# A change to a kernel

A Trainium2 kernel in raw Bass. Each change is traced through the code before it is run; then its result is given, and at the end why.

## The inputs

From the reference program:

~~~python
D_MODEL = 2048
BATCH = 1
SEQ = 256
DEPTH = 2
N_MIXERS = 2
N_META = 16
BLOCK = 128
WINDOW = 128
A_HEAD_DIM = 64
A_Q_HEADS = D_MODEL // A_HEAD_DIM
A_KV_HEADS = A_Q_HEADS // 8
A_GROUP = A_Q_HEADS // A_KV_HEADS
A_WIDTH = A_Q_HEADS * A_HEAD_DIM
A_KV_WIDTH = A_KV_HEADS * A_HEAD_DIM
A_IN = 2 * A_WIDTH + 2 * A_KV_WIDTH
B_HEAD_DIM = 128
B_HEADS = D_MODEL // B_HEAD_DIM
B_WIDTH = B_HEADS * B_HEAD_DIM
B_IN = 4 * B_WIDTH
B_PAD = BLOCK - N_META
N_BUCKETS = 32
MAX_DISTANCE = 128
N_A_LAYERS = (DEPTH + 1) // 2
N_B_LAYERS = DEPTH // 2
DEEPNORM_ALPHA = (2.0 * DEPTH) ** 0.25
DEEPNORM_BETA = (8.0 * DEPTH) ** -0.25
LN_EPS = 1e-5
NEG = -1e30
kernel_name = "hybrid_swa_sink_stickbreak_deepnorm"
_drawn_inputs = setup_inputs
def setup_inputs(seed: int = 0) -> dict:
    key = jax.random.key(seed)
    ks = jax.random.split(key, 10)
    f32 = jnp.float32
    nrm = jax.random.normal
    x = nrm(ks[0], (BATCH, SEQ, D_MODEL), f32)
    meta_tokens = nrm(ks[1], (N_META, D_MODEL), f32)
    rel_bias = 0.5 * nrm(ks[2], (N_BUCKETS, A_Q_HEADS), f32)
    w_in_a = nrm(ks[3], (N_A_LAYERS, D_MODEL, A_IN), f32) * D_MODEL ** -0.5
    sinks_a = 0.5 * nrm(ks[4], (N_A_LAYERS, A_Q_HEADS), f32)
    w_out_a = nrm(ks[5], (N_A_LAYERS, A_WIDTH, D_MODEL), f32) * (A_WIDTH ** -0.5 * DEEPNORM_BETA)
    w_in_b = nrm(ks[6], (N_B_LAYERS, D_MODEL, B_IN), f32) * D_MODEL ** -0.5
    w_out_b = nrm(ks[7], (N_B_LAYERS, B_WIDTH, D_MODEL), f32) * (B_WIDTH ** -0.5 * DEEPNORM_BETA)
    ln_g = 1.0 + 0.02 * nrm(ks[8], (DEPTH, D_MODEL), f32)
    ln_b = 0.02 * nrm(ks[9], (DEPTH, D_MODEL), f32)
    return {"x": x, "meta_tokens": meta_tokens, "rel_bias": rel_bias,
            "w_in_a": w_in_a, "sinks_a": sinks_a, "w_out_a": w_out_a,
            "w_in_b": w_in_b, "w_out_b": w_out_b, "ln_g": ln_g, "ln_b": ln_b}
def setup_inputs(seed=0):
    import zlib
    import numpy as np
    out = dict(_drawn_inputs(seed))
    spreads = {}
    factors = {'rel_bias': 3.276, 'sinks_a': 35.307}
    for name, (base, spread) in spreads.items():
        noise = np.random.default_rng([zlib.crc32(name.encode()), seed]).standard_normal(out[name].shape)
        drawn = base * np.exp(spread * noise) if base else spread * noise
        out[name] = __import__('jax').numpy.asarray(drawn.astype(out[name].dtype))
    for name, factor in factors.items():
        out[name] = (out[name] * factor).astype(out[name].dtype)
    return out
~~~

## The kernel

This version passes the check below. Parts that the changes do not touch are left out, as marked.

~~~python
import numpy as np
import concourse.bass as bass
from concourse import mybir
from contextlib import ExitStack
D = 2048
META = 16
SEQ = 256
T = META + SEQ
BLK = 128
KT = D // 128
HALF = KT // 2
CW = 256
# ... lines 13 to 34 left out
P_OUT_A = P_Q0 + 2 * A_ITERS
P_B = P_OUT_A + D // CW
B_ITERS = 8
P_OUT_B = P_B + 4 * B_ITERS
N_PAIRS = P_OUT_B + D // CW
N_CHUNKS = 2 * N_PAIRS
RAW_SLOTS = 2
SPLIT_SLOTS = 4
SPINS_0 = 16
WORK = 2 * 2 * D
RW = 512
QUARTER = KT // 4
ROW_ITERS = D // RW
def trunk(nc, xT, chunks, rel_bias, sinks, onehot, tab_mask, consts, ln_cols, ln_rows, table, out):
    f32, f32r = mybir.dt.float32, mybir.dt.float32r
    ALU, ACT, AX = mybir.AluOpType, mybir.ActivationFunctionType, mybir.AxisListType
    with ExitStack() as ctx:
# ... lines 52 to 55 left out
        raw = sb("raw", [128, RAW_SLOTS, HALF, CW])
        w_hi = sb("w_hi", [128, SPLIT_SLOTS, HALF, CW], f32r)
        w_lo = sb("w_lo", [128, SPLIT_SLOTS, HALF, CW], f32r)
        h = sb("h", [128, KT, T])
        x_hi = sb("x_hi", [128, KT, T], f32r)
        x_lo = sb("x_lo", [128, KT, T], f32r)
        og_hi = sb("og_hi", [128, KT, T], f32r)
        og_lo = sb("og_lo", [128, KT, T], f32r)
# ... lines 64 to 69 left out
        ln_gb = sb("ln_gb", [128, 2, KT])
# ... lines 71 to 74 left out
        k_hi_cur, k_lo_cur = og_hi[:, KT - 1, :], og_lo[:, KT - 1, :]
# ... lines 76 to 80 left out
        def carve(sizes):
            at, views = 0, {}
            for name, shape in sizes:
                n = int(np.prod(shape))
                v = work[:, at:at + n]
# ... lines 86 to 90 left out
                at += n
            assert at <= WORK, (at, WORK)
# ... lines 93 to 101 left out
        x_flat = [x.rearrange("p a b -> p (a b)") for x in (x_hi, x_lo)]
        ahead = [[x[:, n * HALF * T:n * HALF * T + HALF * CW].rearrange("p (k c) -> p k c", c=CW) for x in x_flat]
# ... lines 104 to 108 left out
        row_gb, scaled_r, stats_row = h_flat[0:2, 0:1024], h_flat[:, 1024:2048], h_flat[0:2, 2048:2176]
        stats = small.rearrange("p a b -> p (a b)")[:, 0:2]
        bank = [ctx.enter_context(nc.psum_tensor(f"bank{n}", [128, 512], f32)) for n in range(8)]
        acc = bank[0:2]
        scores = bank[2:4]
        pt_bank, tab_bank, o_a = bank[4:6], bank[6], bank[7]
        z_bank, o_b, v_turned = bank[2:4], bank[5].rearrange("p (a b) -> p a b", b=SEQ), bank[6]
        row_acc = [bank[2 * j:2 * j + 2] for j in range(ROW_ITERS)]
        last_acc = (bank[7], bank[4])
        k_acc_0 = bank[5:7]
        v_acc = bank[2:4]
        AHEAD = {(P_B - 1, 1): ahead[0], (P_B, 0): ahead[1]}
# ... lines 121 to 128 stand in the diff
                at = SLOTS.get((P, half), at)
            return w_hi[:, at, :, :], w_lo[:, at, :, :]
        def scores_at(i, c):
            if isinstance(i, int) and i == 0 and c >= 2:
                return bank[4 + c]
            return (bank[2], bank[3], bank[6], bank[2])[c]
        v_acc_0 = (bank[4], bank[7])
        spin_bank = bank[7]
        raw_loaded = [sem(f"raw_loaded{s}") for s in range(RAW_SLOTS)]
        hi_ready, lo_ready, half_used = sem("hi_ready"), sem("lo_ready"), sem("half_used")
        tile_full = [sem("tile_full0"), sem("tile_full1")]
        tile_free = [sem("tile_free0"), sem("tile_free1")]
# ... lines 141 to 165 left out
        quarter_used = sem("quarter_used")
# ... lines 167 to 178 left out
        kv_raw = raw.rearrange("p s k c -> p (s k c)").rearrange("p (k s c) -> p k s c", s=2, c=CW)
# ... lines 180 to 182 left out
        def kv_views(n):
            if n < len(KV_PARTS):
                lo, hi = KV_PARTS[n]
                return [(kv_raw[:, k, :, :],) + tuple(w[:, 0:2, k, :] for w in (w_hi, w_lo)) for k in range(lo, hi)]
            chunk, lo, hi = KV_1_PARTS[n - len(KV_PARTS)]
            return [(kv_1_raw[chunk][:, lo:hi, :], w_hi[:, chunk, lo:hi, :], w_lo[:, chunk, lo:hi, :])]
# ... lines 189 to 191 left out
        def _(sp):
            def load(n, slot):
                sp.dma_start(raw[:, slot, :, :].rearrange("p t c -> p (t c)"), chunks[n]) \
# ... lines 195 to 215 left out
            def store(j, c, ready, count):
                sp.wait_ge(ready, count)
                sp.dma_start(out[j * 128:(j + 1) * 128, c * 512:(c + 1) * 512],
                             f["r"][:, j, c * 512:(c + 1) * 512]).then_inc(stored, 16)
            for c in range(4):
                store(0, c, out_ready, c + 1)
            store(1, 2, out_ready, 5)
            store(1, 0, act_out, 1)
            store(1, 3, out_ready, 6)
            store(1, 1, act_out, 2)
            sp.wait_ge(stored, 16 * 8)
        @block.tensor
# ... lines 228 to 237 stand in the diff
                    for u, k in order:
                        kt = half * HALF + k
                        if early and (half, u, k) == (0, 1, 0):
                            early()
                        if late and (half, u, k) == (1, 0, 4):
                            late()
                        if kt == 0 and not banks:
                            pe.wait_ge(tile_free[u], P if free_at is None else free_at)
                        if x_from and u == 0 and kt in x_from[1]:
                            pe.wait_ge(x_from[0], x_from[1].index(kt) + 1)
                        whi, wlo = hi_part[:, k, :], lo_part[:, k, :]
                        part = slice(u * 128, u * 128 + 128)
                        if token_major:
                            o = acc[u][:, 0:CW]
                            terms = ((m_hi[:, kt, part], whi), (m_lo[:, kt, part], whi),
                                     (m_hi[:, kt, part], wlo))
                        else:
                            o = (banks or acc)[u][:, 0:cols.stop - cols.start]
                            terms = ((whi[:, part], m_hi[:, kt, cols]), (whi[:, part], m_lo[:, kt, cols]),
                                     (wlo[:, part], m_hi[:, kt, cols]))
                        for n, (l, r) in enumerate(terms):
                            last = mm(o, l, r, start=(kt == 0 and n == 0), stop=(kt == KT - 1 and n == 2))
                        if half == 0 and (u, k) == order[-1]:
                            last.then_inc(half_used, 1)
                        if kt == KT - 1:
                            last.then_inc(tile_full[u], 1)
                    if half == 0 and between:
                        between()
            ALL, SEQ_COLS = slice(0, T), slice(META, T)
# ... lines 267 to 270 left out
            def first_terms(chunk, u, k):
                kt = k + HALF * (chunk // 2)
                o = (acc, v_acc)[chunk % 2][u][:, 0:T]
                whi, wlo = (w[:, chunk, k, u * 128:u * 128 + 128] for w in (w_hi, w_lo))
                mm(o, whi, x_hi[:, kt, :], start=(kt == 0), stop=False)
                mm(o, whi, x_lo[:, kt, :], start=False, stop=False)
                return mm(o, wlo, x_hi[:, kt, :], start=False, stop=(kt == KT - 1))
# ... lines 278 to 280 left out
            def term_by_term(k):
                tiles = [(o[u][:, 0:T], w_hi[:, c, k, u * 128:u * 128 + 128], w_lo[:, c, k, u * 128:u * 128 + 128])
# ... lines 283 to 289 left out
                for o, whi, _ in tiles:
                    mm(o, whi, x_hi[:, k, :], start=(k == 0), stop=False)
                pe.wait_ge(x_lo_ready, part + 1)
                for o, whi, _ in tiles:
                    mm(o, whi, x_lo[:, k, :], start=False, stop=False)
                pe.wait_ge(kv_lo, k + 1)
                for o, _, wlo in tiles:
                    mm(o, wlo, x_hi[:, k, :], start=False, stop=False)
# ... lines 298 to 305 left out
            last.then_inc(half_used, 1)
            for k in range(HALF):
# ... lines 308 to 310 left out
                for u in range(2):
                    last = first_terms(2, u, k)
                    if k == HALF - 1:
                        last.then_inc(tile_full[u], 1)
            for u in range(2):
                for k in range(HALF):
# ... lines 317 to 319 left out
                    if (u, k) == (0, 0):
                        last.then_inc(half_used, 1)
                last.then_inc(tile_full[u], 1)
# ... lines 323 to 340 left out
            project(P_Q0, x_hi, x_lo, ALL, between=values_a, free_at=P_K + 1)
            def scores_of(i, u):
# ... lines 343 to 345 left out
                banks = [scores_at(i, 2 * u + h2) for h2 in range(2)]
                if not (isinstance(i, int) and i == 0):
                    pe.wait_ge(scores_read, 2 * (4 * i + u))
                elif u:
                    pe.wait_ge(tab_ready, 2)
                for rows, (lo, n), q_cut in ((128, (0, 272), slice(0, 128)), (128, (272, 144), slice(128, 256)),
                                             (16, (416, 16), slice(256, 272))):
                    for step, (q, k) in enumerate(((q_hi, k_hi_cur), (q_hi, k_lo_cur), (q_lo, k_hi_cur))):
                        for h2 in range(2):
                            part = slice(64 * h2, 64 * h2 + 64)
                            m = mm(banks[h2][0:rows, lo:lo + n], q[part, u, q_cut], k[part, 0:n],
# ... lines 357 to 359 left out
            def turn_a(i, pair):
                n = 2 * i + pair
                for b in range(2):
# ... lines 363 to 365 left out
                    if b == 0 and not (isinstance(n, int) and n == 0):
# ... lines 367 to 375 left out
            def value_a(i, pair):
# ... lines 377 to 379 left out
                if not (isinstance(n, int) and n == 0):
                    pe.wait_ge(o_read, n)
                pe.wait_ge(pt_copied, 2 * (n + 1))
                for step in range(3):
                    for b in range(2):
                        cols = slice(64 * b, 64 * b + 64)
                        x, o = a["pt"][:, b, :], o_a[cols, 0:T]
                        n, l, r = ((T, a["V_cur"][:, 0, cols], x[:, 0:PT_K1]),
                                   (144, a["V_cur"][:, 1, cols], x[:, PT_K1:PT_K2]),
                                   (16, a["VL_cur"][:, cols], x[:, PT_K2:SW]))[step]
# ... lines 390 to 392 left out
            project(P_Q0 + 1, x_hi, x_lo, ALL, early=lambda: scores_of(0, 0),
                    between=lambda: scores_of(0, 1))
            def body_a(i, last):
                Pg = P_Q0 + 2 * i
                project(Pg, x_hi, x_lo, ALL, between=lambda: turn_a(i - 1, 0))
# ... lines 398 to 401 left out
                project(Pg + 1, x_hi, x_lo, ALL, between=lambda: value_a(i - 1, 1))
# ... lines 403 to 410 left out
            project(P_OUT_A, og_hi, og_lo, ALL, x_from=(og_lo_ready, list(range(KT))), between=last_heads,
# ... lines 412 to 415 left out
            project(P_OUT_A + 1, og_hi, og_lo, ALL, between=shift_mean)
            with pe.Fori(1, 3) as j:
                for p in range(2):
                    project(P_OUT_A + 2 * j + p, og_hi, og_lo, ALL)
            project(P_B - 2, og_hi, og_lo, ALL)
# ... lines 421 to 428 left out
            project(P_B - 1, og_hi, og_lo, ALL)
            pe.wait_ge(c_summed, KT - 1)
            on_tokens(token_mean, ln["c_sum"], first=True)
            pe.wait_ge(tile_free[1], P_B)
            on_tokens(token_mean, h[:, KT - 1, :], last=True).then_inc(mean_ready, 1)
            pe.wait_ge(sq_summed, KT - 1)
            on_tokens(token_sq, ln["sq_sum"], first=True)
            pe.wait_ge(sq_ready, KT)
            on_tokens(token_sq, ln["sq"][:, 1, :], last=True).then_inc(mean_ready, 1)
            for n, rows in enumerate((ln["c_sum"], h[:, KT - 1, :])):
# ... lines 439 to 449 left out
            def scores_b(i):
                for u in range(2):
                    pe.wait_ge(tile_free[u], P_B + 4 * i + 2)
# ... lines 453 to 480 left out
            def turn_values(i):
                for u in range(2):
                    pe.wait_ge(tile_free[u], P_B + 4 * i + 3)
# ... lines 484 to 499 left out
            def queries_and_keys_0():
                for half in range(2):
                    for k in range(HALF):
                        kt = half * HALF + k
                        tiles = []
                        for pair in range(2):
                            hi_part, lo_part = split_views(P_B + pair, half)
                            cols, banks = ((SEQ_COLS, acc), (ALL, k_acc_0))[pair]
                            for u in range(2):
                                part = slice(u * 128, u * 128 + 128)
                                tiles.append((banks[u][:, 0:cols.stop - cols.start], hi_part[:, k, part],
                                              lo_part[:, k, part], x_hi[:, kt, cols], x_lo[:, kt, cols]))
                        if k == 0:
                            pe.wait_ge(lo_ready, 2 * (P_B + 1) + half - 3)
                        if kt == 0:
                            for u in range(2):
                                pe.wait_ge(tile_free[u], P_B)
                            pe.wait_ge(pt_copied, PT_A)
                            pe.wait_ge(x_hi_ready, X_A + 1)
                            for o, whi, wlo, xh, _ in tiles:
                                mm(o, whi, xh, start=True, stop=False)
                                mm(o, wlo, xh, start=False, stop=False)
                        pe.wait_ge(x_lo_ready, X_A + kt + 1)
                        for n, (o, whi, wlo, xh, xl) in enumerate(tiles):
                            if kt:
                                mm(o, whi, xh, start=False, stop=False)
                            last = mm(o, whi, xl, start=False, stop=False)
                            if kt:
                                last = mm(o, wlo, xh, start=False, stop=(kt == KT - 1))
                            if kt == KT - 1:
                                last.then_inc(tile_full[n % 2], 1)
                            if kt == HALF - 1 and n % 2:
                                last.then_inc(half_used, 1)
                            elif kt < HALF - 1 and n == 1:
                                last.then_inc(first_step, 1)
            def body_b(i):
                P = P_B + 4 * i
# ... lines 537 to 550 stand in the diff
                body_b(i)
            def residual_rows():
                pe.wait_ge(h_offset, KT)
                pe.wait_ge(o_read, O_A + KT)
                pe.wait_ge(pt_copied, PT_A + 2 * B_ITERS)
                for n in range(8):
                    j, tg = n // 4, n % 4
                    if n >= 6:
                        pe.wait_ge(r_ready, n - 5)
                    for q in range(4):
                        m = nc.tensor.transpose(bank[2 + n % 6][:, q * 128:(q + 1) * 128],
                                                h[:, 4 * tg + q, META + 128 * j:META + 128 * (j + 1)], ident[:])
                    m.then_inc(ht_ready, 1)
                pe.wait_ge(og_lo_ready, O_A + KT)
# ... lines 565 to 571 stand in the diff
                    for n, (m, w) in enumerate(terms):
                        last = mm(o[:, 0:cols.stop - cols.start], m[:, kt, part], w,
                                  start=(kt == 0 and n == 0), stop=(kt == KT - 1 and n == 2))
                return last
            def quarter_arrived(j, c):
                pe.wait_ge(lo_ready, 2 * P_OUT_B + 4 * j + c - 3)
            pe.wait_ge(og_lo_ready, O_A + HALF)
            for j in range(ROW_ITERS - 1):
                if j == 1:
                    pe.wait_ge(r_ready, 8)
                for c in range(4):
                    quarter_arrived(j, c)
                    for u in range(2):
                        if j == 0 and c == 0:
                            pe.wait_ge(tile_free[u], P_OUT_B)
                        last = row_quarter(row_acc[j][u], u, c, slice(0, RW))
                        if c == 3:
                            last.then_inc(tile_full[u], 1)
                        elif u == 1:
# ... lines 591 to 593 left out
            for c in range(4):
                quarter_arrived(ROW_ITERS - 1, c)
                last = row_quarter(row_acc[ROW_ITERS - 1][0], 0, c, slice(0, RW))
# ... lines 597 to 600 left out
                    last = row_quarter(last_acc[n], 1, c, slice(n * CW, (n + 1) * CW))
                last.then_inc(last_full, 1)
            pe.wait_ge(r_ready, 8)
            for c in range(2):
                pe.wait_ge(r_scaled, c + 1)
                mm(bank[2 + c][:], ident[:], scaled_r[:, c * 512:(c + 1) * 512], start=True, stop=False)
            pe.wait_ge(tile_free[0], P_OUT_B + 3)
            pe.wait_ge(stats_ready, 2)
            nc.tensor.transpose(acc[0][0:2, 0:128], stats, ident[:]).then_inc(stats_turned, 1)
            pe.wait_ge(row_gb_loaded, 16)
            pe.wait_ge(stats_copied, 1)
            for c in range(2):
# ... lines 613 to 620 stand in the diff
            if isinstance(P, int) and (P, half) in FREE:
                eng.wait_ge(*FREE[P, half])
            else:
                eng.wait_ge(half_used if half == 0 else tile_full[1], P - 1)
        def step_done(eng, n):
            if 2 * n >= HALF:
                eng.wait_ge(*((first_step, 2 * n - HALF + 3) if 2 * n < 2 * HALF - 2 else (half_used, P_B + 1)))
        @block.scalar
        def _(act):
            A = nc.scalar.activation
# ... lines 631 to 640 stand in the diff
                A(dst, src[u][:, cols], ACT.Copy, scale=scale).then_inc(tile_free[u], 1)
            def x_part(n):
                act.wait_ge(x_loaded[n], 16)
                cut = slice(*X_PARTS[n])
                A(x_hi[:, cut, :], h[:, cut, :], ACT.Copy).then_inc(x_hi_ready, 1)
            def guess_rstd(y, v, ready, at, done):
                act.wait_ge(ready, at)
                A(y, v, ACT.Ln).then_inc(rs_guess, 1)
                act.wait_ge(rs_guess, done + 1)
                A(y, y, ACT.Exp, scale=-0.5).then_inc(rs_guess, 1)
            def kv_part_hi(n):
                if n == 0:
                    return
                act.wait_ge(kv_loaded[n], 16)
                for r, h_part, _ in kv_views(n):
                    A(h_part, r, ACT.Copy).then_inc(kv_hi, 1)
# ... lines 657 to 660 left out
            split_hi(2, 0)
            for u in range(2):
                evac(P_K, u, a["kT"][:, u, :], slice(0, T))
            split_hi(2, 1)
            for u in range(2):
                evac(P_V, u, a["gate"][:, u, :], slice(0, T))
            split_hi(3, 0)
            act.wait_ge(setup_loaded, 16 * 5)
            flat = setup["consts"].rearrange("p a b -> p (a b)")
            for dst, lo, n in ((ident_r, 0, 128), (mask_r, 128, 256 + 2 * META), (neg_upper_r, 512, 128),
                               (neg_ones_r, 640, 128)):
                A(dst[:], flat[:, lo:lo + n], ACT.Copy).then_inc(consts_ready, 1)
            for u in range(2):
                act.wait_ge(vt_ready, u + 1)
                A(a["V"][:, :, u * 128:(u + 1) * 128],
                  pt_bank[u][:, 0:256].rearrange("p (a b) -> p a b", b=128), ACT.Copy).then_inc(v_copied, 1)
                A(a["VL"][0:16, u * 128:(u + 1) * 128], pt_bank[u][0:16, 256:384], ACT.Copy).then_inc(v_copied, 1)
            split_hi(3, 1)
            def queries(P, i, us=range(2)):
                if not (isinstance(i, int) and i == 0):
# ... lines 681 to 683 left out
            def queries_hi(i):
                act.wait_ge(tile_free[1], P_Q0 + 1 if isinstance(i, int) and i == 0 else P_Q0 + 2 * i)
                A(q_hi, a["q"], ACT.Copy).then_inc(q_hi_ready, 1)
            queries(P_Q0, 0)
            queries_hi(0)
            split_hi(4, 0)
            split_hi(4, 1)
            def exps(i, cs=range(4)):
                act.wait_ge(shift_step, 2 * (i + 1))
                for c in cs:
                    for s, (lo, n, rows) in enumerate(((0, 272, 128), (272, 144, 128), (416, 16, 16))):
                        col = 4 * s + c
                        t = a["t"][0:rows, c, lo:lo + n]
                        A(t, t, ACT.Exp, bias=neg_max[0:rows, col:col + 1],
                          accum_out=row_sum[0:rows, col:col + 1]).then_inc(probs_exp, 1)
                if 3 in cs:
                    A(sink_exp, sink_shift, ACT.Exp).then_inc(probs_exp, 1)
            def copies(i, pair):
                n = 2 * i + pair
                if not (isinstance(n, int) and n == 0):
                    act.wait_ge(pv_done, 2 * n)
                for b in range(2):
                    act.wait_ge(pt_ready, 2 * n + b + 1)
                    A(a["pt"][:, b, :], pt_bank[b][:, 0:SW], ACT.Copy).then_inc(pt_copied, 1)
            def gate_tanh(P, i):
                for u in range(2):
                    act.wait_ge(tile_full[u], P + 1)
                    if not (isinstance(i, int) and i == 0):
                        act.wait_ge(o_read, 2 * i)
                    A(a["gate"][:, u, :], acc[u][:, 0:T], ACT.Tanh, scale=0.5).then_inc(gate_exp, 1)
            def gated_hi(i, pair):
                act.wait_ge(o_read, 2 * i + pair + 1)
                A(og_hi[:, 2 * i + pair, :], a["og"], ACT.Copy).then_inc(og_hi_ready, 1)
            split_hi(5, 0)
# ... lines 718 to 722 left out
            split_hi(5, 1)
            def body_a(i, last):
                Pg = P_Q0 + 2 * i
                if isinstance(i, int) and i == 1:
                    copies(i - 1, 0)
                    split_hi(Pg + 2, 0)
                else:
                    split_hi(Pg + 2, 0)
# ... lines 731 to 733 left out
                split_hi(Pg + 2, 1)
                copies(i - 1, 1)
                exps(i)
                if not last:
                    split_hi(Pg + 3, 0)
                gated_hi(i - 1, 1)
                if last:
                    gate_tanh(Pg + 1, i)
                    split_hi(Pg + 3, 0)
                else:
                    queries(Pg + 1, i + 1)
                split_hi(Pg + 3, 1)
# ... lines 746 to 755 left out
            def square(t, u, ready, count):
                act.wait_ge(ready, count)
                if not (isinstance(t, int) and t + u < 2):
                    act.wait_ge(sq_summed, t + u - 1)
                A(ln["sq"][:, u, :], h[:, t + u, :], ACT.Square).then_inc(sq_ready, 1)
            split_hi(P_OUT_A + 2, 0)
            split_hi(P_OUT_A + 2, 1)
            act.wait_ge(mean_ready, 1)
            A(ln["shift"], bank[2][:, 0:T], ACT.Copy, scale=float(D // CW)).then_inc(shift_ready, 1)
            for u in range(2):
                square(0, u, c_ready, u + 1)
            for n in range(6):
                P = P_OUT_A + 1 + n
                split_hi(P + 2, 0)
                if P >= P_B - 3:
                    split_hi(P + 2, 1)
                for u in range(2):
                    square(2 + 2 * n, u, tile_free[u], P + 1)
                if P < P_B - 3:
                    split_hi(P + 2, 1)
            for half in range(2):
                split_hi(P_B + 1, half)
            for u in range(2):
                square(KT - 2, u, tile_free[u], P_B)
            guess_rstd(ln["rstd"], ln["var"], ln_step, 4, 0)
            def offset(n):
                for t in (2 * n, 2 * n + 1):
                    act.wait_ge(x_lo_ready, X_A + t + 1)
                    A(h[:, t, :], h[:, t, :], ACT.Identity, bias=ln_gb[:, 1, t:t + 1]).then_inc(h_offset, 1)
            for n in range(KT // 2):
                step_done(act, n)
# ... lines 787 to 808 stand in the diff
                        A(b["kT"][:, T:T + META], k_acc[u][:, SEQ:T], ACT.Copy)
# ... lines 810 to 820 stand in the diff
                    act.wait_ge(z_ready, 2 * i + n + 1)
                    A(w, z, ACT.Abs).then_inc(sp_abs, 1)
                for n, (z, w) in enumerate(parts):
                    act.wait_ge(sp_abs, 2 * i + n + 1)
                    A(w, w, ACT.Exp, scale=-1.0).then_inc(sp_exp, 1)
                for n, (z, w) in enumerate(parts):
                    act.wait_ge(sp_exp, 2 * i + n + 1)
                    A(w, w, ACT.Ln, bias=1.0).then_inc(sp_ln, 1)
                for u in range(2):
# ... lines 830 to 840 stand in the diff
                act.wait_ge(vtb_ready, 2 * i + 1)
# ... lines 842 to 855 stand in the diff
            body_b(0)
            with act.Fori(1, B_ITERS) as i:
                body_b(i)
            act.wait_ge(og_lo_ready, O_A + KT)
            act.dma_start(f["gb"], ln_rows.to_broadcast([128, 2, D])).then_inc(rows_loaded, 16)
            for n in range(8):
                j, tg = n // 4, n % 4
                act.wait_ge(ht_ready, n + 1)
                A(f["r"][:, j, tg * 512:(tg + 1) * 512], bank[2 + n % 6][:], ACT.Copy, scale=ALPHA) \
                    .then_inc(r_ready, 1)
            act.dma_start(row_gb, ln_rows[0, :, 0:1024]).then_inc(row_gb_loaded, 16)
            for j in range(ROW_ITERS - 1):
                for c in range(4):
                    act.wait_ge(raw_loaded[c % 2], 16 * (P_OUT_B + 2 * j + c // 2 + 1))
                    act.wait_ge(*((quarter_used, 3 * j + c + 1) if c < 3 else (tile_full[1], P_OUT_B + j + 1)))
                    A(w_hi[:, c, :, :], raw[:, c % 2, :, :], ACT.Copy).then_inc(hi_ready, 1)
            for u in range(2):
                guess_rstd(bn_mv[:, u, 2:3], bn_mv[:, u, 1:2], fin_step, 5 * u + 2, 2 * u + 2)
            act.wait_ge(stats_turned, 1)
            A(stats_row, acc[0][0:2, 0:128], ACT.Copy).then_inc(stats_copied, 1)
            act.wait_ge(fin_step, 10)
            for c in range(2):
                act.wait_ge(sums_ready, c + 1)
                A(f["r"][:, 1, c * 512:(c + 1) * 512], bank[2 + c][:], ACT.Identity, scale=bn_mv[:, 1, 2:3]) \
                    .then_inc(act_out, 1)
# ... lines 881 to 888 stand in the diff
                 .then_inc(lo_ready, 1)
            def x_rest(n):
                cut = slice(*X_PARTS[n])
                dve.wait_ge(x_hi_ready, n + 1)
                V.tensor_tensor(x_lo[:, cut, :], h[:, cut, :], x_hi[:, cut, :].bitcast(f32), ALU.subtract) \
                 .then_inc(x_lo_ready, 1)
            V.memset(small[:], 0.0).then_inc(sink_ready, 1)
            for n in range(2):
                V.memset(pt_bank[n][:, PT_M:SW], 0.0).then_inc(banks_cleared, 1)
            def kv_part_lo(n):
                dve.wait_ge(kv_loaded[n], 16)
                for m, (r, h_part, l_part) in enumerate(kv_views(n)):
# ... lines 901 to 914 left out
            split_lo(2, 0)
            split_lo(2, 1)
# ... lines 917 to 926 left out
            split_lo(3, 0)
            split_lo(3, 1)
            queries_lo(0)
            split_lo(4, 0)
# ... lines 931 to 933 left out
            def row_maxima(i):
                dve.wait_ge(bias_loaded, 80 * (i + 1))
                for c in range(4):
                    if c % 2 == 0 and not (isinstance(i, int) and i == 0):
# ... lines 938 to 968 left out
            def gated(P, i, pair):
                dve.wait_ge(pv_done, 4 * i + 2 * pair + 2)
                dve.wait_ge(tile_free[pair], P + 1)
                if pair or not (isinstance(i, int) and i == 0):
# ... lines 973 to 985 left out
            split_lo(4, 1)
            split_lo(5, 0)
            normalise(0)
            queries_lo(1)
            split_lo(5, 1)
            def body_a(i, last):
                Pg = P_Q0 + 2 * i
                split_lo(Pg + 2, 0)
# ... lines 994 to 997 left out
                split_lo(Pg + 2, 1)
                gated(Pg, i - 1, 1)
                normalise(i)
                if last:
                    gated_lo(i - 1, 1)
                    gates(Pg + 1, i)
                    split_lo(Pg + 3, 0)
                else:
                    split_lo(Pg + 3, 0)
                    gated_lo(i - 1, 1)
                split_lo(Pg + 3, 1)
# ... lines 1009 to 1017 left out
            def residual(P, u, t):
                dve.wait_ge(tile_full[u], P + 1)
# ... lines 1020 to 1034 left out
            def combined(P, u, t):
                dve.wait_ge(tile_full[u], P + 1)
                dve.wait_ge(prepared_rows, t - 1)
                V.tensor_tensor(h[:, t, :], h[:, t, :], acc[u][:, 0:T], ALU.add).then_inc(tile_free[u], 1)
            def out_a(P, t):
                if P >= P_B - 3:
                    split_lo(P + 2, 0)
                for u in range(2):
                    if u and P == P_B - 2:
                        split_lo(P_B, 1)
                    combined(P, u, t + u)
                    if u == 0 and P < P_B - 3:
                        split_lo(P + 2, 0)
                    if u and P == P_B - 3:
                        split_lo(P + 2, 1)
# ... lines 1050 to 1053 left out
                if P < P_B - 3:
                    split_lo(P + 2, 1)
# ... lines 1056 to 1063 left out
            split_lo(P_OUT_A + 2, 0)
            split_lo(P_OUT_A + 2, 1)
# ... lines 1066 to 1074 left out
            for half in range(2):
                split_lo(P_B + 1, half)
            combined(P_B - 1, 0, KT - 2)
            dve.wait_ge(tile_free[0], P_B)
            V.tensor_tensor(ln["c_sum"], ln["c_sum"], h[:, KT - 2, :], ALU.add).then_inc(c_summed, 1)
            squared(KT - 2, 0)
            combined(P_B - 1, 1, KT - 1)
            def newton(y, v, tmp, step, at):
                V.tensor_tensor(tmp, v, y, ALU.mult).then_inc(step, 1)
                dve.wait_ge(step, at + 1)
                V.scalar_tensor_tensor(tmp, tmp, -0.5, y, ALU.mult, ALU.mult).then_inc(step, 1)
                dve.wait_ge(step, at + 2)
                V.scalar_tensor_tensor(y, tmp, 1.5, y, ALU.add, ALU.mult).then_inc(step, 1)
                dve.wait_ge(step, at + 3)
# ... lines 1089 to 1105 left out
            def rest(n):
                step_done(dve, n)
                for t in (2 * n, 2 * n + 1):
                    dve.wait_ge(x_hi_ready, X_A + t + 1)
                    V.scalar_tensor_tensor(x_lo[:, t, :], h[:, t, :], ln_gb[:, 1, t:t + 1],
                                           x_hi[:, t, :].bitcast(f32), ALU.add, ALU.subtract).then_inc(x_lo_ready, 1)
            dve.wait_ge(ln_step, 4)
            dve.wait_ge(rs_guess, 2)
            newton(ln["rstd"], ln["var"], ln["tmp"], ln_step, 4)
            dve.wait_ge(mean_ready, 4)
            centre(0)
            dve.wait_ge(rstd_ready, 1)
            for n in range(KT // 2):
                scaled(n)
# ... lines 1120 to 1132 stand in the diff
                    dve.wait_ge(sp_ln, 2 * i + n + 1)
                    V.scalar_tensor_tensor(s, z, 0.0, w, ALU.max, ALU.add).then_inc(sp_ready, 1)
                for u in range(2):
                    dve.wait_ge(sp_hi_ready, 2 * i + u + 1)
                    V.tensor_tensor(sp_lo[:, B_HEADS[u]], b["sp"][:, B_HEADS[u]], sp_hi[:, B_HEADS[u]].bitcast(f32),
                                    ALU.subtract).then_inc(sp_lo_ready, 1)
                v_acc = v_acc_0 if isinstance(i, int) else acc
                for u in range(2):
                    dve.wait_ge(tile_full[u], P + 3)
                    if u:
# ... lines 1143 to 1154 stand in the diff
                     .then_inc(gateb_den, 1)
                    dve.wait_ge(gateb_den, 4 * i + 2 * u + 1)
                    V.reciprocal(b["gate"][:, u, :], b["gate"][:, u, :]).then_inc(gateb_den, 1)
# ... lines 1158 to 1166 stand in the diff
                    dve.wait_ge(og_lo_ready, O_A + 2 * i + u)
                    V.tensor_tensor(b["og"], o_b[:, u, :], b["gate"][:, u, :], ALU.mult).then_inc(o_read, 1)
                    dve.wait_ge(o_read, O_A + 2 * i + u + 1)
                    dve.wait_ge(og_hi_ready, O_A + 2 * i + u + 1)
                    V.tensor_tensor(og_lo[:, 2 * i + u, 0:SEQ], b["og"], og_hi[:, 2 * i + u, 0:SEQ].bitcast(f32),
                                    ALU.subtract).then_inc(og_lo_ready, 1)
            body_b(0)
            with dve.Fori(1, B_ITERS) as i:
                body_b(i)
            dve.wait_ge(r_ready, 8)
            def out_cols(u, j):
                r = f["r"][:, u, RW * j:RW * (j + 1)]
                dve.wait_ge(tile_full[u], P_OUT_B + j + 1)
# ... lines 1180 to 1182 left out
            for j in range(ROW_ITERS - 1):
                P = P_OUT_B + 2 * (j + 1)
                split_lo(P, 0)
                split_lo(P, 1)
                split_lo(P + 1, 0)
                for u in range(2):
                    out_cols(u, j)
                split_lo(P + 1, 1)
            def last_cols(u):
                groups = ((row_acc[ROW_ITERS - 1][0], RW),) if u == 0 else ((last_acc[0], CW), (last_acc[1], CW))
                for n, (o, width) in enumerate(groups):
                    r = f["r"][:, u, D - RW + CW * n:D - RW + CW * n + width]
# ... lines 1195 to 1239 left out
        def _(pool):
# ... lines 1241 to 1252 left out
            def stage(i, first):
# ... lines 1254 to 1263 left out
                def hankel(dst, at, rows, cols):
                    src = bass.AP(table, 4 * i * TAB + at, [[1, rows], [TAB, 4], [1, cols]])
# ... lines 1266 to 1286 left out
def backwards(ap):
    (p, n), (step, count) = ap.ap
    return bass.AP(ap.tensor, ap.offset + step * (count - 1), [[p, n], [-step, count]])
def both(ap, apart):
    (p, n), (step, count) = ap.ap
    return bass.AP(ap.tensor, ap.offset, [[p, n], [apart, 2], [step, count]])
def half_slot(P):
    if isinstance(P, int):
        return P % 2
    return P.guaranteed_mod_val % 2
def ln_gb_at(ln_gb, n, t):
    return ln_gb[:, n, t:t + 1] if isinstance(t, int) else ln_gb[:, n, bass.ds(t, 1)]
# ... lines 1299 to 1302 left out
def kernel(**inputs):
# ... lines 1304 to 1318 left out
    cols = [w_a[:, 2048:2304], w_a[:, 2304:2560], qa[:, 0:CW], qa[:, CW:2 * CW]]
    for i in range(8):
        cols.append(ga[:, i * CW:(i + 1) * CW])
        if i < 6:
            cols.append(qa[:, (i + 2) * CW:(i + 3) * CW])
    cols += [w_oa[feats][:, i * CW:(i + 1) * CW] for i in range(8)]
    for i in range(8):
        cols += [w_b[:, n * D + i * CW:n * D + (i + 1) * CW] for n in range(4)]
    halves = [c.reshape(2, HALF, 128, CW).transpose(0, 2, 1, 3) for c in cols]
# ... lines 1328 to 1330 left out
    rows = [w_ob[:, i * RW:(i + 1) * RW].reshape(4, QUARTER, 128, RW).transpose(0, 2, 1, 3) for i in range(ROW_ITERS)]
# ... lines 1332 to 1343 left out
    arrays = {
        "xT": np.concatenate([meta, x], 0).T.reshape(KT, 128, T).transpose(1, 0, 2),
# ... lines 1346 to 1351 left out
        "ln_cols": np.stack([g[0].reshape(KT, 128).T, bb[0].reshape(KT, 128).T], 1),
# ... lines 1353 to 1363 left out
~~~

## The check

Each version is built for the chip and then run in the instruction-level simulator with its race detector on. The run must end, and the outputs must be finite and agree with the reference within bounds. A version can fail by a data race, a semaphore race, a deadlock, NaN or inf, wrong values, a read of memory that it has not written, or a refusal by the build. The simulator fills memory that was never written with NaN and refuses most reads of bytes that still belong to an earlier tile.

## Change 1, to the kernel above

~~~diff
--- before.py
+++ after.py
@@ -121,8 +121,11 @@
         SLOTS = {(P_B, 1): 3, (P_B + 1, 0): 0, (P_B + 1, 1): 1}
         token_mean, token_sq = bank[3][:, 0:TOK], bank[5][:, 0:TOK]
         mean_rows, rstd_rows = bank[2][:, 0:T], bank[4][:, 0:T]
-        def split_views(P, half):
+        B_SLOTS = (2, 0, 3, 1)
+        def split_views(P, half, layer_b=False):
             at = 2 * half_slot(P) + half
+            if layer_b or isinstance(P, int) and P >= P_B + 2:
+                at = B_SLOTS[at]
             if isinstance(P, int):
                 if (P, half) in AHEAD:
                     return AHEAD[P, half]
@@ -228,10 +231,10 @@
         def _(pe):
             mm = nc.tensor.matmul
             def project(P, m_hi, m_lo, cols, x_from=None, between=None, token_major=False, late=None,
-                        banks=None, free_at=None, early=None):
+                        banks=None, free_at=None, early=None, layer_b=False):
                 for half in range(2):
                     pe.wait_ge(lo_ready, 2 * P + half - 3)
-                    hi_part, lo_part = split_views(P, half)
+                    hi_part, lo_part = split_views(P, half, layer_b)
                     order = [(u, k) for u in range(2) for k in range(HALF)]
                     if x_from and half:
                         order = [(u, k) for ks in (range(HALF - 2), range(HALF - 2, HALF)) for u in range(2) for k in ks]
@@ -537,14 +540,14 @@
                 if isinstance(i, int):
                     queries_and_keys_0()
                 else:
-                    project(P, x_hi, x_lo, SEQ_COLS)
-                    project(P + 1, x_hi, x_lo, ALL)
+                    project(P, x_hi, x_lo, SEQ_COLS, layer_b=True)
+                    project(P + 1, x_hi, x_lo, ALL, layer_b=True)
                 project(P + 2, x_hi, x_lo, ALL, between=lambda: scores_b(i),
-                        banks=v_acc_0 if isinstance(i, int) else None)
+                        banks=v_acc_0 if isinstance(i, int) else None, layer_b=True)
                 def mid():
                     tails(i)
                     turn_values(i)
-                project(P + 3, x_hi, x_lo, SEQ_COLS, between=mid)
+                project(P + 3, x_hi, x_lo, SEQ_COLS, between=mid, layer_b=True)
                 attend_b(i)
             body_b(0)
             with pe.Fori(1, B_ITERS) as i:
@@ -565,7 +568,7 @@
             def row_quarter(o, u, c, cols):
                 for k in range(QUARTER):
                     kt = QUARTER * c + k
-                    whi, wlo = (w[:, c].rearrange("p a b -> p (a b)")[:, k * RW + cols.start:k * RW + cols.stop]
+                    whi, wlo = (w[:, B_SLOTS[c]].rearrange("p a b -> p (a b)")[:, k * RW + cols.start:k * RW + cols.stop]
                                 for w in (w_hi, w_lo))
                     part = slice(u * 128, u * 128 + 128)
                     terms = ((og_hi, whi), (og_lo, whi), (og_hi, wlo))
@@ -613,8 +616,8 @@
                 mm(bank[2 + c][:], stats_row, row_gb[:, c * 512:(c + 1) * 512], start=False, stop=True) \
                     .then_inc(sums_ready, 1)
         FREE = {(P_B, 1): (tile_full[1], P_B - 2), (P_B + 1, 0): (half_used, P_B - 1),
-                (P_B + 1, 1): (tile_full[1], P_B - 1), (P_B + 2, 0): (half_used, P_B + 2),
-                (P_B + 2, 1): (tile_full[1], P_B + 2)}
+                (P_B + 1, 1): (tile_full[1], P_B - 1), (P_B + 2, 0): (half_used, P_B),
+                (P_B + 2, 1): (half_used, P_B + 2), (P_B + 3, 0): (tile_full[1], P_B + 2)}
         def wait_slot_free(eng, P, half):
             if isinstance(P, int) and (P, half) in AHEAD:
                 return
@@ -631,10 +634,10 @@
             for n, cut in enumerate(X_PARTS[:X_EARLY]):
                 act.dma_start(h[:, slice(*cut), :], xT[:, slice(*cut), :]).then_inc(x_loaded[n], 16)
             nc.scalar.preload_act_table_set("exp_and_others")
-            def split_hi(P, half):
+            def split_hi(P, half, layer_b=False):
                 act.wait_ge(raw_loaded[half], 16 * (P - 1))
                 wait_slot_free(act, P, half)
-                A(split_views(P, half)[0], raw[:, half, :, :], ACT.Copy).then_inc(hi_ready, 1)
+                A(split_views(P, half, layer_b)[0], raw[:, half, :, :], ACT.Copy).then_inc(hi_ready, 1)
             def evac(P, u, dst, cols, scale=1.0):
                 act.wait_ge(tile_full[u], P + 1)
                 src = v_acc if isinstance(P, int) and P == P_V else acc
@@ -787,22 +790,22 @@
                 for t in (2 * n, 2 * n + 1):
                     act.wait_ge(normed, t + 1)
                     A(x_hi[:, t, :], h[:, t, :], ACT.Identity, bias=ln_gb[:, 1, t:t + 1]).then_inc(x_hi_ready, 1)
-                if n == 5:
-                    split_hi(P_B + 2, 0)
-                elif n >= 2:
-                    offset(n - 2)
-            for n in (3, 6, 7):
+                if n in (2, 5):
+                    split_hi(P_B + 2, n // 3)
+                elif n > 2:
+                    offset((n - 3, n - 4)[n > 5])
+            for n in range(4, 8):
                 offset(n)
             def body_b(i):
                 P = P_B + 4 * i
                 k_acc = k_acc_0 if isinstance(i, int) else acc
                 if not isinstance(i, int):
-                    split_hi(P + 2, 0)
+                    split_hi(P + 2, 0, True)
                 for u in range(2):
                     evac(P, u, b["q"][:, u, :], slice(0, SEQ), B_SCALE)
                 if not isinstance(i, int):
-                    split_hi(P + 2, 1)
-                    split_hi(P + 3, 0)
+                    split_hi(P + 2, 1, True)
+                    split_hi(P + 3, 0, True)
                 for u in range(2):
                     act.wait_ge(tile_full[u], P + 2)
                     if u:
@@ -810,11 +813,10 @@
                     A(b["kT"][:, B_KEYS[u]] if u else b["kT"][:, 0:T], k_acc[u][:, 0:SEQ if u else T], ACT.Copy) \
                         .then_inc(tile_free[u], 1)
                 if isinstance(i, int):
-                    split_hi(P + 2, 1)
-                    split_hi(P + 3, 0)
+                    split_hi(P + 3, 0, True)
+                split_hi(P + 3, 1, True)
                 if not isinstance(i, int):
-                    split_hi(P + 3, 1)
-                    split_hi(P + 4, 0)
+                    split_hi(P + 4, 0, True)
                 parts = [(z_bank[u][:, 0:c.stop - c.start], b["w"][:, c]) for u, c in enumerate(B_HEADS)]
                 act.wait_ge(pv_done, PV_A + 2 * i)
                 for n, (z, w) in enumerate(parts):
@@ -830,11 +832,9 @@
                     act.wait_ge(sp_ready, 2 * i + u + 1)
                     A(sp_hi[:, B_HEADS[u]], b["sp"][:, B_HEADS[u]], ACT.Copy).then_inc(sp_hi_ready, 1)
                 if isinstance(i, int):
-                    split_hi(P + 3, 1)
-                    split_hi(P + 4, 0)
-                else:
-                    split_hi(P + 4, 1)
-                    split_hi(P + 5, 0)
+                    split_hi(P + 4, 0, True)
+                split_hi(P + 4, 1, True)
+                split_hi(P + 5, 0, True)
                 for n, (z, w) in enumerate(parts):
                     act.wait_ge(tail_ready, 2 * i + n + 1)
                     A(w, z, ACT.Exp).then_inc(pt_copied, 1)
@@ -842,14 +842,10 @@
                 A(b["V"].rearrange("p a b -> p (a b)"), v_turned[:], ACT.Copy).then_inc(vb_copied, 1)
                 act.wait_ge(vtb_ready, 2 * i + 2)
                 A(b["V_last"], bank[5][:, 0:128], ACT.Copy).then_inc(vb_copied, 1)
-                if isinstance(i, int):
-                    split_hi(P + 4, 1)
                 for u in range(2):
                     act.wait_ge(tile_full[u], P + 3 + 1)
                     A(b["gate"][:, u, :], acc[u][:, 0:SEQ], ACT.Exp, scale=-1.0).then_inc(gateb_exp, 1)
-                if isinstance(i, int):
-                    split_hi(P + 5, 0)
-                split_hi(P + 5, 1)
+                split_hi(P + 5, 1, True)
                 for u in range(2):
                     act.wait_ge(o_read, O_A + 2 * i + u + 1)
                     A(og_hi[:, 2 * i + u, 0:SEQ], b["og"], ACT.Copy).then_inc(og_hi_ready, 1)
@@ -881,8 +877,8 @@
         @block.vector
         def _(dve):
             V = nc.vector
-            def split_lo(P, half):
-                hi_part, lo_part = split_views(P, half)
+            def split_lo(P, half, layer_b=False):
+                hi_part, lo_part = split_views(P, half, layer_b)
                 dve.wait_ge(raw_loaded[half], 16 * (P - 1))
                 dve.wait_ge(hi_ready, 2 * P + half - 3)
                 V.tensor_tensor(lo_part, raw[:, half, :, :], hi_part.bitcast(f32), ALU.subtract) \
@@ -1120,13 +1116,17 @@
                 if n + 1 < KT // 2:
                     centre(n + 1)
                 rest(n)
-                if n == KT // 2 - 2:
+                if n == KT // 2 - 3:
                     split_lo(P_B + 2, 0)
             def body_b(i):
                 P = P_B + 4 * i
-                ahead = ((3, 1), (4, 0))
-                for p, half in ((2, 1), (3, 0)) if isinstance(i, int) else ((2, 0), (2, 1), (3, 0)) + ahead:
-                    split_lo(P + p, half)
+                if not isinstance(i, int):
+                    split_lo(P + 2, 0, True)
+                split_lo(P + 2, 1, True)
+                split_lo(P + 3, 0, True)
+                split_lo(P + 3, 1, True)
+                if not isinstance(i, int):
+                    split_lo(P + 4, 0, True)
                 parts = [(z_bank[u][:, 0:c.stop - c.start], b["w"][:, c], b["sp"][:, c]) for u, c in enumerate(B_HEADS)]
                 dve.wait_ge(pt_copied, PT_A + 2 * i)
                 for n, (z, w, s) in enumerate(parts):
@@ -1143,12 +1143,10 @@
                         V.tensor_copy(b["vT"][:, T:T + META], v_acc[u][:, SEQ:T])
                     V.tensor_copy(b["vT"][:, B_KEYS[u]] if u else b["vT"][:, 0:T], v_acc[u][:, 0:SEQ if u else T]) \
                         .then_inc(tile_free[u], 1)
-                if isinstance(i, int):
-                    for p, half in ahead:
-                        split_lo(P + p, half)
-                split_lo(P + 4, 1)
-                if not isinstance(i, int):
-                    split_lo(P + 5, 0)
+                    if u == 0 and isinstance(i, int):
+                        split_lo(P + 4, 0, True)
+                split_lo(P + 4, 1, True)
+                split_lo(P + 5, 0, True)
                 for u in range(2):
                     dve.wait_ge(gateb_exp, 2 * i + u + 1)
                     V.tensor_scalar(b["gate"][:, u, :], b["gate"][:, u, :], 1.0, None, ALU.add) \
@@ -1158,9 +1156,7 @@
                     dve.wait_ge(gateb_den, 4 * i + 2 * u + 2)
                     V.tensor_tensor(b["gate"][:, u, :], acc[u][:, 0:SEQ], b["gate"][:, u, :], ALU.mult) \
                      .then_inc(tile_free[u], 1)
-                if isinstance(i, int):
-                    split_lo(P + 5, 0)
-                split_lo(P + 5, 1)
+                split_lo(P + 5, 1, True)
                 for u in range(2):
                     dve.wait_ge(pv_done, PV_A + 2 * i + u + 1)
                     dve.wait_ge(tile_free[u], P + 4)
~~~

### Trace

1. Hunks in order.
   - `split_views` gains `B_SLOTS = (2, 0, 3, 1)`, applied when `layer_b` is set or when P is an int of at least P_B+2. It selects slots of `w_hi` and `w_lo`.
   - `project` passes `layer_b` on, and the four projects of layer B set it.
   - `row_quarter` reads `w[:, B_SLOTS[c]]`.
   - `FREE` alters (P_B+2, 0) and (P_B+2, 1), and adds (P_B+3, 0).
   - `split_hi` gains `layer_b`, and the calls in the ACT prologue and `body_b` move.
   - `split_lo` gains `layer_b`, and the DVE calls after `rest(n)` and in `body_b` move.
   - No PSUM bank or shape changes. The semaphores involved include hi_ready, lo_ready, half_used and tile_full.

2. Numbers. The `cols` list has 4+8+6 = 18 entries before layer A's output weights, so P_OUT_A = 18, P_B = 26 and P_OUT_B = 58. Both P_B and P_OUT_B are even. Under the new map an even P has half 0 in slot 2 and half 1 in slot 0. An odd P has half 0 in slot 3 and half 1 in slot 1.

3. Are the transition slots free?
   - (28,0) goes to slot 2, last used by (25,0). Half 0 of project 25 raises half_used to 26, and `(half_used, P_B)` is 26.
   - (28,1) goes to slot 0, held by (27,0) through SLOTS. `queries_and_keys_0` raises half_used twice at kt = 7, to 28, and the wait is P_B+2 = 28.
   - (29,0) goes to slot 3, held by (26,1). tile_full[1] reaches 28 at kt = 15, and the wait is 28.
   - (29,1) goes to slot 1, held by (27,1). The default wait is tile_full[1] >= 28.
   All four agree, given that matmuls complete in program order, as the Trainium skill's TensorE page states.

4. Does the ACT prologue cover every offset? At n = 2 it runs split_hi(28,0) and at n = 5 split_hi(28,1). n = 3, 4, 6, 7 run offsets 0, 1, 2, 3, and the last loop runs 4 to 7. Each appears once. The n = 5 wait, half_used 28, needs PE to finish kt = 7, hence `x_lo` up to tile 7. DVE's `rest(3)` supplies that from x_hi tiles ACT has already issued. There is no cycle.

5. Is there a cycle in `body_b(0)`? ACT issues (29,0) and (29,1) after the k copies, and DVE takes (28,1), (29,0), (29,1) in that order. After sp_hi, ACT issues (30,0), which needs half_used 29, then (30,1), which needs tile_full[1] 29. Project 28 supplies both without `tile_free`, because it is given `banks`. ACT's (31,0) needs half_used 30, so project 29 must pass half 0 with tile_free[u] at 29. DVE raises those around `split_lo(P + 4, 0, True)`, whose hi part ACT issued before (31,0). Project 29's second half needs lo_ready 56, from (29,1), which is already issued. (31,1) follows the gate Exp. The printed waits close without a cycle, and hi_ready and lo_ready still count in chunk order.

6. The loop, i = 1, 4, 7. ACT's and DVE's split orders equal the earlier loop's, and only the slots are permuted. At i = 1, (32,0) in slot 2 replaces (30,0) after half_used 31. At i = 4 the same relation holds with P = 42. At i = 7, P = 54, so (58,0), (58,1), (59,0), (59,1) land in slots 2, 0, 3, 1. `row_quarter` for j = 0 reads B_SLOTS[0..3] = 2, 0, 3, 1. These match.

7. Who fills the slots for j = 1 to 3 of the row output? ACT's tail is printed and no hunk touches it: `A(w_hi[:, c, :, :], raw[:, c % 2, :, :], ACT.Copy).then_inc(hi_ready, 1)`. It writes slots 0, 1, 2, 3 for c = 0 to 3, not B_SLOTS[c]. DVE meanwhile calls `split_lo(P, 0)` with int P = 60. This satisfies `P >= P_B + 2`, so its hi_part is slot 2 and its lo_part is slot 2. PE at j = 1, c = 0 reads slot 2 as well. The writer and both readers disagree.

8. Does that write race with PE? For the first refill (j = 0) ACT waits `(quarter_used, 3 * j + c + 1) if c < 3`.
   - c = 0: it waits for 1, meaning quarter 0 is done, which released slot 2. ACT writes slot 0, which PE reads in quarter 1. Only the omitted placement of `residual_rows` could order quarter 1 first, through ht_ready.
   - c = 1: it waits for 2, meaning quarter 1 is done. ACT writes `w_hi[:, 1]`, which PE reads in quarter 3 (B_SLOTS[3] = 1). Quarter 3 starts only after quarter 2.

9. Could another wait order c = 1 after quarter 3? ACT also waits `raw_loaded[1]` at 16*59, the load of chunk (60,1). Its raw half was last read by split_lo(59,1), which belongs to the preceding refill and does not depend on PE's quarter 3. The ht_ready increments that ACT waits for come from `residual_rows`. Its call site is left out. `pe.wait_ge(og_lo_ready, O_A + HALF)` before the row loop suggests a call around quarter 1. Even if it came later than that, quarter_used at 2 is the only printed bound tied to the quarters. tile_full[1] is waited on only at c = 3. Quarter 3 of j = 0 therefore has no printed ordering before the ACT write at c = 1.

10. Are the values also wrong? DVE's split_lo(60,0) subtracts slot 2's old high part from the new raw chunk. Its sum with the old high part still approximates the new weight, though less closely in the third term. If ACT's c = 2 copy then replaces slot 2 with a different quarter, PE's j = 1 quarter 0 may pair a high part of one quarter with a low part of another. Later quarters have similar mixtures, so the output columns would be far off. A refill at j = 1 repeats the same unordered write: c = 1 after quarter_used 5 while quarter 3 of j = 1 is ahead.

11. Weighing. The permutation holds through layer B and the first row pass. The ACT refill keeps plain index c, while its waits now release B_SLOTS[c]. The first fault to be met is ACT overwriting `w_hi` slot 0 or slot 1 while PE's reads of it in row pass 0 are unordered, which the race detector should report. Wrong output columns come second. The forecast is a data race on `w_hi` in the row output's refill.

Verdict before the run: it fails with a data race (chance of passing: 3 in 100).

### Result

The version failed with a data race.

~~~text
RaceCondition: Single-core race (core 0)
READ(w_hi) without proper synchronization with prior op WRITE(w_hi) which is Activation instruction #574, but this READ is only synchronized with Activation instructions through #565.
Prior Instruction I-4425 : ACT Activation wait:S[quarter_used]>=2 out=[dt.float32r@w_hi_set+2048:[[8192, 128], [1, 2048]]] in=[dt.float32@raw_set+2048:[[4096, 128], [1, 2048]], 0, 1, 0] func=ActivationFunctionType.Copy  update:S[hi_ready]++1
Current Instruction I-3328 :  PE Matmult wait:S[lo_ready]>=116 out=[dt.float32@bank0_set:[[512, 128], [1, 512]]] in=[dt.float32r@w_hi_set+2048:[[8192, 128], [1, 512]], dt.float32r@og_hi_set+3264:[[4352, 128], [1, 128]]] start_tensor_calc=False stop_tensor_calc=False tile_size=(128, 128) tile_position=(0, 0) 
~~~

## Trying a fix

Step 8 found this. The PE read waiting `lo_ready` >= 116 is row pass 0, quarter 3, slot `B_SLOTS[3]` = 1 (offset 2048). ACT I-4425, `quarter_used` >= 2, is the c = 1 refill of that slot. The refill's destination must be indexed through `B_SLOTS`.

~~~diff
--- before.py
+++ after.py
@@ -865,5 +865,5 @@
                     act.wait_ge(raw_loaded[c % 2], 16 * (P_OUT_B + 2 * j + c // 2 + 1))
                     act.wait_ge(*((quarter_used, 3 * j + c + 1) if c < 3 else (tile_full[1], P_OUT_B + j + 1)))
-                    A(w_hi[:, c, :, :], raw[:, c % 2, :, :], ACT.Copy).then_inc(hi_ready, 1)
+                    A(w_hi[:, B_SLOTS[c], :, :], raw[:, c % 2, :, :], ACT.Copy).then_inc(hi_ready, 1)
             for u in range(2):
                 guess_rstd(bn_mv[:, u, 2:3], bn_mv[:, u, 1:2], fin_step, 5 * u + 2, 2 * u + 2)
~~~

Refill c now writes slot 2, 0, 3 or 1, exactly the slot that quarter c released, and `split_lo` at P = 60, 62 and 64 computes the same four. High and low parts match again, so the step 10 value fault also goes. No count or space changes. The refill for c = 3 keeps its `tile_full[1]` wait. A fault in left-out tail lines that index slots remains possible but unlikely. Chance of passing: 93 in 100.

The patched version passed the check.

The pass confirms that ACT's refill, `split_lo` and PE's `row_quarter` now agree on the slots; the patched version was not run on a chip. The patch cures the fault and adds no wait, so it gives up no overlap and no part of the change. The printed lines show no other place to mend. The simulator's pass also bears out, for this version, the forecast's remark about left-out tail lines, which was a guess.

## Why change 1 failed

The rule comes from the code: a refill may overwrite a slot only when it is ordered, directly or through other waits, after the quarter that last reads that slot. Before the change, ACT's refill and PE's reads both used plain c, so the wait for quarter c protected the slot that the refill wrote.

A chip would be harmed too: the Trainium skill's architecture page says engines run in parallel and are ordered only by semaphores, so PE could multiply by the next pass's weights.

The trace in hindsight. The forecast was right. Step 8 decided it, with its c = 1 case. The recount of 26, 58, the waits 28, 16*59 and 5, and the slot order holds. One clause of step 5 is false: project 28 does not supply both counts without `tile_free`. `banks` drops only the wait in `project` itself; `scores_b(0)` runs between its halves and waits for `tile_free[u]` at 28, so `tile_full[1]` 29 depends on it. ACT issues the q and k copies that raise it before (30,1), so the finding of no cycle stands, and the patched version's pass agrees.

Steps 8 and 9 left open where `residual_rows` is called, and the "around quarter 1" placing was a guess. The failing run settles that no unseen wait orders slot 1. The message does not name the slot 0 case at c = 0.

Step 10's wrong values were never run to an output. The patched version does not have that mismatch, and its outputs passed.

To carry over. When a change permutes the slots of a shared buffer, check every writer and reader that indexes the buffer directly, not only those that go through the changed helper, and see that each write is ordered after the last read of that very slot.
